# A change to a kernel

A Trainium2 kernel in Tile. Each change is traced through the code before it is run; then its result is given, and at the end why.

## The reference

~~~python
import numpy as np
def setup_inputs():
    batch, seq, d_model, r = 16, 512, 768, 16
    return {
        "x": np.random.randn(batch, seq, d_model).astype(np.float32),
        "A": np.random.randn(d_model, r).astype(np.float32) * 0.1,
        "B": np.random.randn(r, d_model).astype(np.float32) * 0.1,
        "scale": 0.5,
    }
def reference(x: np.ndarray, A: np.ndarray, B: np.ndarray, scale: float) -> np.ndarray:
    lora = np.matmul(np.matmul(x, A), B)
    return (x + scale * lora).astype(np.float32)
import numpy as _np_drawn
_drawn = setup_inputs
def setup_inputs():
    _np_drawn.random.seed(5108608)
    return _drawn()
~~~

## The kernel

This version passes the check below.

~~~python
from contextlib import ExitStack
import concourse.bass as bass
import concourse.tile as tile
from concourse import bass_utils, mybir
from concourse.bass import ds, ts
from concourse._compat import with_exitstack
MM_DT = mybir.dt.float16
PARTS = [8, 8, 16, 16, 16]
GROUP = 8
SUB = 4
APART = 4
SETS, SET = 3, 4
@with_exitstack
def kernel_body(
    ctx: ExitStack,
    tc: tile.TileContext,
    x: bass.AP,
    A: bass.AP,
    B: bass.AP,
    scale: bass.AP,
    out: bass.AP,
):
    nc = tc.nc
    fp32 = mybir.dt.float32
    P = 128
    Q = 32
    NQ = P // Q
    x2 = x.flatten_outer_dims()
    out2 = out.flatten_outer_dims()
    T, D = x2.shape
    R = A.shape[1]
    NC = D // 64
    NG = sum(PARTS) // GROUP
    PAIRS = GROUP // 2
    assert sum(PARTS) * P == T and NG * GROUP == sum(PARTS)
    sc = float(scale)
    def sb(name, shape, dtype):
        return nc.alloc_sbuf_tensor(name, shape, dtype).ap()
    def ps(name, shape):
        return nc.alloc_psum_tensor(name, shape, fp32).ap()
    ROOM = sum(PARTS[:-1])
    x_all = sb("x_sb", [P, ROOM, D], fp32)
    a_rows = sb("a_rows", [P, 64 * R], fp32)
    a_t = sb("a_t", [P, 2, R, Q], fp32)
    w_one = sb("w_one", [Q, NC, 2, R], MM_DT)
    b_rows = sb("b_rows", [P, D], fp32)
    b_half = sb("b_half", [P, D], MM_DT)
    pick = sb("pick", [P, NQ, Q], MM_DT)
    w_bd = sb("w_bd", [P, NC, 2, P], MM_DT)
    b_mm = sb("b_mm", [P, D], MM_DT)
    xn = sb("xn", [P, GROUP, D], MM_DT)
    xt = sb("xt", [P, GROUP, D], MM_DT)
    y_bd = sb("y_bd", [P, GROUP, P], MM_DT)
    lora = [ps(f"lora_ps{i}", [P, 2, D]) for i in range(2)]
    y_ps = ps("ps_yt", [P, GROUP, Q])
    sems = []
    def sem(name):
        sems.append(nc.alloc_semaphore(name))
        return sems[-1]
    parts = []
    where = []
    tok = 0
    for i, S in enumerate(PARTS):
        parts.append(tok)
        where += [(i, s) for s in range(S)]
        tok += S * P
    def memory(t2, i, s, n):
        S = PARTS[i]
        return t2[ds(parts[i], S * P), :].rearrange("(p s) d -> p s d", s=S)[:, ds(s, n), :]
    def held(i, s, n):
        return tiles(where.index((i, s)), n)
    def tiles(t, n):
        return x_all[:, ds(t % ROOM, n), :]
    LOADS = [
        (0, 0, 2), (0, 2, 6), (1, 0, 8), (2, 0, 8), (2, 8, 8), (3, 0, 16), (4, 0, 8), (4, 8, 8)
    ]
    s_load = [sem(f"s_load{k}") for k in range(len(LOADS))]
    def load_of(t):
        i, s = where[t]
        return next(k for k, ld in enumerate(LOADS) if ld[0] == i and ld[1] <= s < ld[1] + ld[2])
    assert SETS * SET == NC
    s_a, s_b = sem("s_a"), sem("s_b")
    s_ready, s_brows, s_pick = sem("s_ready"), sem("s_brows"), sem("s_pick")
    s_w, s_bh, s_bp, s_bm = sem("s_w"), sem("s_bh"), sem("s_bp"), sem("s_bm")
    s_first, s_narrow, s_turned, s_taken = sem("s_first"), sem("s_narrow"), sem("s_turned"), sem("s_taken")
    s_y, s_spread, s_lora = sem("s_y"), sem("s_spread"), sem("s_lora")
    s_free = [sem(f"s_free{p}") for p in range(PAIRS)]
    s_out0, s_out1, s_raise = sem("s_out0"), sem("s_out1"), sem("s_raise")
    s_sum, s_out = sem("s_sum"), sem("s_out")
    MMS = 2 * NC
    STORES = [(0, 0, 8), (1, 0, 8), (2, 0, 16), (3, 0, 16), (4, 0, 16)]
    STORED = [where.index((i, s + n - 1)) // GROUP for i, s, n in STORES]
    section = ExitStack()
    section.enter_context(tc.tile_critical(no_gpsimd_drain=True))
    def on_sync(e):
        def load(k):
            ld = LOADS[k]
            e.dma_start(out=held(*ld), in_=memory(x2, *ld)).then_inc(s_load[k], 16)
        def summed(k):
            e.wait_ge(s_sum, k + 1)
            if STORED[k] + 1 < NG:
                e.sem_inc(s_free[PAIRS - 1], 1)
        def store(k, done):
            st = STORES[k]
            e.dma_start(out=memory(out2, *st), in_=held(*st)).then_inc(done, 16)
        load(0)
        load(1)
        e.wait_ge(s_ready, 1)
        blocks = A.rearrange("(c e) r -> c (e r)", e=64)
        for c in range(SETS):
            e.dma_start(
                out=a_rows[c : SET * SET : SET, :], in_=blocks[ds(c * SET, SET), :]
            ).then_inc(s_a, 16)
        e.wait_ge(s_brows, 1)
        e.dma_start(out=b_rows[0 : R * APART : APART, :], in_=B).then_inc(s_b, 16)
        for k in range(2, len(LOADS) - 2):
            load(k)
        for p in range(2, PAIRS):
            e.sem_inc(s_free[p], 1)
        summed(0)
        summed(1)
        e.wait_ge(s_lora, 2 * PAIRS + 2)
        store(0, s_out0)
        store(1, s_out1)
        e.wait_ge(s_out0, 16)
        load(len(LOADS) - 2)
        e.wait_ge(s_out1, 16)
        load(len(LOADS) - 1)
        for k in range(2, len(STORES)):
            summed(k)
            if k == 2:
                e.wait_ge(s_raise, 6)
            store(k, s_out)
    here = set()
    def narrowed(e, copy, g, first, n=SUB):
        t = g * GROUP + first
        for k in dict.fromkeys(load_of(t + k) for k in range(n)):
            if (e, k) not in here:
                here.add((e, k))
                e.wait_ge(s_load[k], 16)
        if g:
            e.wait_ge(s_taken, g)
        ins = copy(out=xn[:, ds(first, n), :], in_=tiles(t, n))
        ins.then_inc(s_narrow if g else s_first if first else s_a, 1)
    def on_gpsimd(e):
        e.memset(a_rows[0:Q], 0.0).then_inc(s_ready, 1)
        e.memset(b_rows, 0.0).then_inc(s_brows, 1)
        e.memset(pick, 0.0).then_inc(s_pick, 1)
        e.memset(w_bd.rearrange("p c k m -> p (c k m)").bitcast(fp32), 0.0)
        e.memset(y_bd.rearrange("p s m -> p (s m)").bitcast(fp32), 0.0).then_inc(s_ready, 1)
        e.wait_ge(s_pick, 1)
        e.affine_select(
            out=pick, in_=pick, compare_op=mybir.AluOpType.not_equal, fill=1.0, base=0,
            pattern=[[0, NQ], [-APART, Q]], channel_multiplier=1,
        ).then_inc(s_pick, 1)
        narrowed(e, e.tensor_copy, 0, 0, SUB // 2)
        e.wait_ge(s_pick, 2)
        e.wait_ge(s_b, 16)
        e.tensor_copy(out=b_half, in_=b_rows).then_inc(s_bh, 1)
        e.wait_ge(s_ready, 3)
        e.tensor_copy(
            out=w_one.rearrange("i (c e) k r -> i c e (k r)", c=SETS),
            in_=a_t[0:Q].rearrange("i k r (e c) -> i c e (k r)", c=SET)[:, 0:SETS, 0:SET, :],
        ).then_inc(s_w, 1)
        e.wait_ge(s_w, 1)
        for b in range(NQ):
            e.tensor_copy(
                out=w_bd[ds(b * Q, Q), :, :, ds(b * Q, R)], in_=w_one
            ).then_inc(s_w, 1)
            e.wait_ge(s_w, b + 2)
        for g in range(1, NG):
            narrowed(e, e.tensor_copy, g, SUB)
    def on_scalar(e):
        narrowed(e, e.copy, 0, SUB // 2, SUB // 2)
        narrowed(e, e.copy, 0, SUB)
        e.wait_ge(s_bp, 1)
        e.copy(out=b_mm, in_=lora[0][:, 0, :]).then_inc(s_bm, 1)
        for g in range(NG):
            if g + 1 < NG:
                narrowed(e, e.copy, g + 1, 0)
            e.wait_ge(s_y, g + 1)
            for b in range(NQ):
                q = ds(b * Q, Q)
                last = e.mul(out=y_bd[q, :, q], in_=y_ps[q, :, :], mul=sc)
            last.then_inc(s_spread, 1)
    def on_vector(e):
        e.wait_ge(s_a, SETS * 16 + 1)
        e.transpose(
            out=a_t[0:Q].rearrange("i k r c -> i (k r) c"),
            in_=a_rows[0:Q].rearrange("c (i k r) -> c (k r) i", k=2, r=R),
        ).then_inc(s_ready, 1)
        def turned(first, n):
            ts = [v[:, ds(first, n), :].bitcast(fp32) for v in (xt, xn)]
            return e.transpose(out=ts[0], in_=ts[1])
        def summed(g, p):
            xs = tiles(g * GROUP + 2 * p, 2)
            e.wait_ge(s_lora, g * PAIRS + p + 1)
            ins = e.tensor_tensor(out=xs, in0=xs, in1=lora[p % 2], op=mybir.AluOpType.add)
            if p + 1 == PAIRS and g in STORED:
                ins.then_inc(s_sum, 1)
            elif g + 1 < NG or p + 2 < PAIRS:
                ins.then_inc(s_free[p], 1)
        for h in range(2):
            e.wait_ge(s_first, h + 1)
            ins = turned(h * SUB, SUB)
        ins.then_inc(s_turned, 1)
        for g in range(NG):
            if g + 1 < NG:
                e.wait_ge(s_y, g + 1)
                e.wait_ge(s_narrow, 2 * (g + 1))
                turned(0, GROUP).then_inc(s_turned, 1)
            for p in range(PAIRS):
                summed(g, p)
    def on_tensor(e):
        xv = xt.rearrange("p s (c j k) -> p s c j k", c=NC, k=2)
        def projected(first, last):
            for m in range(first, last):
                c, k = divmod(m, 2)
                mm = e.matmul(
                    y_ps, w_bd[:, c, k, :], xv[:, :, c, :, k],
                    start=(m == 0), stop=(m == MMS - 1),
                )
                if m == 0:
                    mm.then_inc(s_turned, -1)
                if m == 1:
                    mm.then_inc(s_taken, 1)
                if m == MMS - 1:
                    mm.then_inc(s_y, 1)
        def raised(p):
            if p == 0:
                e.wait_ge(s_spread, 1)
            free = s_free[(p + 2) % PAIRS]
            e.wait_ge(free, 1)
            t = lora[p % 2]
            mms = []
            for k in range(2):
                for n0, w in ((0, 512), (512, 256)) if k == 0 else ((0, 256), (256, 512)):
                    mms.append(e.matmul(
                        t[:, k, ds(n0, w)], y_bd[:, 2 * p + k, :], b_mm[:, ds(n0, w)],
                        start=True, stop=True,
                    ))
            if p == 0:
                mms[0].then_inc(s_raise, 1)
                mms[2].then_inc(s_spread, -1)
            mms[1].then_inc(free, -1)
            mms[-1].then_inc(s_lora, 1)
        e.wait_ge(s_pick, 2)
        e.wait_ge(s_bh, 1)
        for n0, w in ((0, 512), (512, 256)):
            last = e.matmul(
                lora[0][:, 0, ds(n0, w)], pick.rearrange("p b r -> p (b r)"),
                b_half[:, ds(n0, w)], start=True, stop=True,
            )
        last.then_inc(s_bp, 1)
        e.wait_ge(s_w, 1 + NQ)
        e.wait_ge(s_turned, 1)
        projected(0, MMS)
        e.wait_ge(s_bm, 1)
        with e.Fori(0, NG - 1):
            raised(0)
            raised(1)
            e.wait_ge(s_turned, 1)
            projected(0, MMS // 2)
            raised(2)
            raised(3)
            projected(MMS // 2, MMS)
        for p in range(PAIRS):
            raised(p)
    on_sync(nc.sync)
    on_gpsimd(nc.gpsimd)
    on_scalar(nc.scalar)
    on_vector(nc.vector)
    on_tensor(nc.tensor)
    nums = [s.num for s in sems]
    assert nums == list(range(nums[0], nums[0] + len(nums))) and sems[-2:] == [s_sum, s_out]
    nc.gpsimd.wait_ge(s_sum, len(STORED))
    nc.gpsimd.sem_clear(range(nums[0], s_sum.num))
    nc.gpsimd.wait_ge(s_out, (len(STORES) - 2) * 16)
    nc.gpsimd.sem_clear(range(s_sum.num, s_out.num + 1))
    section.close()
_INS = ['x', 'A', 'B', 'scale']
_OUTS = [((16, 512, 768), 'float32')]
_NUMBERS = {'scale': 0.5}
def kernel(**inputs):
    import numpy as _np
    import concourse.bacc as _bacc
    import concourse.tile as _tile
    from concourse import mybir as _mybir
    from concourse.bass_utils import run_bass_kernel_spmd as _run
    nc = _bacc.Bacc("TRN2", target_bir_lowering=False, num_devices=1)
    arrays, args = {}, []
    for name in _INS:
        if name in _NUMBERS:
            args.append(_NUMBERS[name])
            continue
        a = _np.ascontiguousarray(inputs[name])
        if a.dtype.kind in "iu":
            a = a.astype(_np.int64)
        arrays[f"in_{name}_dram"] = a
        args.append(nc.dram_tensor(f"in_{name}_dram", a.shape, _mybir.dt.from_np(a.dtype), kind="ExternalInput").ap())
    for i, (shape, dtype) in enumerate(_OUTS):
        dt = _mybir.dt.from_np(_np.dtype(dtype))
        args.append(nc.dram_tensor(f"out_{i}_dram", shape, dt, kind="ExternalOutput").ap())
    with _tile.TileContext(nc) as tc:
        kernel_body(tc, *args)
    r = _run(nc, [arrays], core_ids=[0])
    got = tuple(r.results[0][f"out_{i}_dram"] for i in range(len(_OUTS)))
    return got[0]
~~~

## The check

Each version is built for the chip and then run in the instruction-level simulator with its race detector on. The run must end, and the outputs must be finite and agree with the reference within bounds. A version can fail by a data race, a semaphore race, a deadlock, NaN or inf, wrong values, a read of memory that it has not written, or a refusal by the build. The simulator fills memory that was never written with NaN and refuses most reads of bytes that still belong to an earlier tile. Tile gives a tile its slot at its first write; tiles of one tag take their slots in the order in which the code first writes them, while other ready work may be reordered; a deadlock over slots is found when the kernel is built. The race detector takes semaphore waits and drains, with what follows from them, as order. Queue order serves between TensorE's matmuls and transposes, except in the row-tile case below; on another engine it does not order a compute instruction's write after an earlier compute instruction's read, whatever the distance. It also counts as data races, when nothing orders them, two engines on one PSUM bank and 32-partition quadrant, reads included; two matmuls from different row tiles of one tiling mode into one bank and quadrant; and two Pool instructions in which different Q7 cores both read or both write the same 16 partitions, the cores being counted from each operand's start partition. A wait on an engine's compute instruction covers its earlier compute instructions. Most reads of SBUF or PSUM bytes last written under another tensor's name are refused, padding included.

## Change 1, to the kernel above

~~~diff
--- before.py
+++ after.py
@@ -90,8 +90,11 @@
     MMS = 2 * NC
     STORES = [(0, 0, 8), (1, 0, 8), (2, 0, 16), (3, 0, 16), (4, 0, 16)]
     STORED = [where.index((i, s + n - 1)) // GROUP for i, s, n in STORES]
+    ld = LOADS[0]
+    first = nc.sync.dma_start(out=held(*ld), in_=memory(x2, *ld))
     section = ExitStack()
-    section.enter_context(tc.tile_critical(no_gpsimd_drain=True))
+    mark = section.enter_context(tc.tile_critical(no_gpsimd_drain=True))
+    tc.declare_no_dep(mark, first.ins, reason="the section waits for the load itself")
     def on_sync(e):
         def load(k):
             ld = LOADS[k]
@@ -103,7 +106,6 @@
         def store(k, done):
             st = STORES[k]
             e.dma_start(out=memory(out2, *st), in_=held(*st)).then_inc(done, 16)
-        load(0)
         load(1)
         e.wait_ge(s_ready, 1)
         blocks = A.rearrange("(c e) r -> c (e r)", e=64)
~~~

### Trace

1. Hunk one adds, before the critical section, `first = nc.sync.dma_start(out=held(*ld), in_=memory(x2, *ld))` for `LOADS[0] = (0, 0, 2)`: it writes `x_all[:, 0:2, :]` and carries no `.then_inc`. It also binds the section as `mark` and calls `tc.declare_no_dep(mark, first.ins, ...)`. Hunk two removes `load(0)` from `on_sync`, which was the DMA that did `.then_inc(s_load[0], 16)`.

2. Names. `ld` and `first` are new at function level. `load` binds its own local `ld`; `load_of` has `ld` inside a generator expression. `narrowed(e, copy, g, first, n)` has `first` as a parameter, as do `turned` and `projected`. `held` calls `tiles(where.index((0, 0)), 2)`, giving `x_all[:, 0:2, :]`; `memory` gives `x2[0:1024]` rearranged to `[128, 2, 768]`. Both are shaped `[128, 2, 768]` fp32, legal for a sync queue DMA. The names close harmlessly.

3. Who increments `s_load[0]` now? The list `s_load = [sem(f"s_load{k}") ...]` still allocates eight. In `on_sync` the calls are `load(1)`, `load(k)` for `range(2, len(LOADS) - 2)` = 2..5, then `load(6)` and `load(7)`. None is `load(0)`. The new DMA has no `then_inc(s_load[0], 16)`. No other line adds to `s_load[0]`.

4. Who waits on `s_load[0]`? In `narrowed(e, e.tensor_copy, 0, 0, SUB // 2)` on GpSimd: t = 0, n = 2, so tiles 0 and 1. `load_of(0)`: `where[0] = (0, 0)`, and `ld[1] <= s < ld[1] + ld[2]` is 0 <= 0 < 2, so k = 0. `load_of(1)` is also 0. The set is {0}, and `(e, 0)` is not in `here`, so `e.wait_ge(s_load[0], 16)` is emitted. Scalar's first call is first = 2, tiles 2 and 3, load 1, so it does not wait on load 0.

5. Could the section itself provide the wait or the increment? The reason string says "the section waits for the load itself", which is the wait of step 4 on `s_load[0]`. Tile generates semaphores for an instruction outside the critical section, from its own set; it does not know that `s_load[0]`, allocated by `nc.alloc_semaphore`, should be raised by this DMA. The increment is only what the code attaches, and nothing is attached. `declare_no_dep` would further drop the edge between the section and the load.

6. Follow the value. `s_load[0]` stays 0, so GpSimd stops at `wait_ge(s_load[0], 16)` after the `affine_select`. Already issued: the memsets, so `s_ready` reaches 2, `s_brows` 1, `s_pick` 2. Vector waits `s_a >= SETS * 16 + 1` = 49: three DMAs give 48, and the +1 comes from `ins.then_inc(... s_a, 1)` with g = 0, first = 0, which is the GpSimd copy after the stuck wait. So Vector stops. Tensor waits `s_bh >= 1`, which GpSimd gives later; it stops. Scalar does its two copies into `xn`, raising `s_first` to 2, then waits `s_bp`, from Tensor; it stops. Sync issues `load(1)` through `load(5)`, then `summed(0)` waits `s_sum >= 1` from Vector; it stops. All five engines wait, with no outstanding increment.

7. Would something else be met before this? The build might dislike the argument order or the type returned by `tile_critical`; `mark` is used as an instruction, and the printed lines do not show what `enter_context` yields. The Trainium skill does not settle either point. A race on `x_all[:, 0:2, :]` between the DMA write and the GpSimd read cannot come first, since that read sits behind the wait that never passes. The final `sem_clear` calls sit behind `s_sum >= 5` and are never reached.

8. Other places: `mark` has no other use; the DMA's Tile-side completion semaphore touches no kernel semaphore, and the assert that `nums` are consecutive reads numbers allocated before it, unaffected.

9. Ranking: the missing increment of `s_load[0]` is certain on every schedule and stalls all engines, whether found when the build checks the section or when the simulator stops. A refusal of `declare_no_dep` by the build is possible but unsupported by the lines. The forecast is a hang at `e.wait_ge(s_load[0], 16)` on GpSimd.

Verdict before the run: it deadlocks (chance of passing: 4 in 100).

### Result

The version deadlocked.

~~~text
DeadlockException: Deadlock detected!
simulate(): machine quiescent with 14 timeline(s) still parked — deadlock:
  The program has branches, so an instruction said to be still to come may never run.
  Core 0: PL is stuck at I-101 (TensorCopy, kernel.py:145): s_load0 (Sem100) is 0 and must be >= 16. Nothing found on this core adds to it.
  Core 0: DVE is stuck at I-202 (StreamTranspose, kernel.py:190): s_a (Sem108) is 48 and must be >= 49. PL I-101 (TensorCopy, kernel.py:145) would add 1, but PL is stuck at it.
  Core 0: PE is stuck at I-294 (Matmult, kernel.py:252): s_bh (Sem114) is 0 and must be >= 1. PL I-104 (TensorCopy, kernel.py:161) would add 1, but comes 2 instructions after I-101, where PL is stuck.
  Core 0: ACT is stuck at I-140 (TensorCopy, kern
~~~

## Trying a fix

Steps 3 and 6 found it: s_load0 (Sem100) is 0 against 16, with PL stuck at I-101, and DVE, PE and likely ACT, where the message is cut, behind it. The moved load must itself add 16 to s_load[0].

~~~diff
--- before.py
+++ after.py
@@ -93,4 +93,5 @@
     ld = LOADS[0]
     first = nc.sync.dma_start(out=held(*ld), in_=memory(x2, *ld))
+    first.then_inc(s_load[0], 16)
     section = ExitStack()
     mark = section.enter_context(tc.tile_critical(no_gpsimd_drain=True))
~~~

The load stays ahead of the section and now raises s_load[0] to 16, so the GpSimd copy passes after the data has landed, and s_a reaches 49. The clear of s_load[0] stays behind s_sum, hence behind that wait. The main risk is that Tile gives this DMA a completion semaphore of its own and the build refuses a second update, or that declare_no_dep is refused; no printed line excludes either. Chance of passing: 66 in 100.

The patched version was refused by the build.

~~~text
AssertionError: I-55: the kernel's semaphore updates (s_load0) are all that bass accepts on this instruction, which leaves Tile no room for the update it orders the instruction by. Put the kernel's then_inc on a later instruction.
  line 307, in kernel: with _tile.TileContext(nc) as tc:
~~~

### A second try, on top of the first

The first try named the right missing increment, but its patch fell short: the build refuses I-55 before anything runs. `first` is issued outside any critical section, so Tile orders it by an update of its own, while `first.then_inc(s_load[0], 16)` already takes all the updates that the instruction accepts. Inside the section the kernel's DMAs carry `then_inc` without this conflict, as `load(1)` does. With Tile's edge to the section cancelled, nothing printed shows that moving the increment alone would prove that the data landed. One repair is to let the early load carry only the kernel's update. A small critical section of its own, ahead of the large one, does that. `declare_no_dep` then has no separately ordered load to name, and goes; GpSimd's wait for s_load[0] remains.

~~~diff
--- before.py
+++ after.py
@@ -92,9 +92,8 @@
     STORED = [where.index((i, s + n - 1)) // GROUP for i, s, n in STORES]
     ld = LOADS[0]
-    first = nc.sync.dma_start(out=held(*ld), in_=memory(x2, *ld))
-    first.then_inc(s_load[0], 16)
+    with tc.tile_critical(no_gpsimd_drain=True):
+        nc.sync.dma_start(out=held(*ld), in_=memory(x2, *ld)).then_inc(s_load[0], 16)
     section = ExitStack()
-    mark = section.enter_context(tc.tile_critical(no_gpsimd_drain=True))
-    tc.declare_no_dep(mark, first.ins, reason="the section waits for the load itself")
+    section.enter_context(tc.tile_critical(no_gpsimd_drain=True))
     def on_sync(e):
         def load(k):
~~~

In its own section the load should need no Tile update, so its single update raises s_load[0] to 16 and the GpSimd copy waits for the landed data. The later clear still follows that wait. Tile may order the second section after the first, which cannot close a cycle, because the first waits for nothing. The remaining risk is how two adjoining sections are joined at the build, which the printed lines do not show. Chance of passing: 77 in 100.

The patched version passed the check.

The run confirms that a load in its own section can carry the kernel's increment and precede the large section; the patched version was not run on a chip. It cures the fault. It gives up the `declare_no_dep` line, so Tile may order the second section after the first; whether that line could be kept is untested. The first try said that no printed line excludes a refusal of `declare_no_dep`. The deadlock message did: the simulator ran on change 1, so the build had accepted that call.

## Why change 1 failed

The deciding rule comes from the code and the first message: a wait on a hand-allocated semaphore needs an increment that the code attaches, and Tile's own tracking of an outside DMA supplies none. Before the change, `load(0)` inside the section attached it. The first try's refusal adds a second rule: an `nc.sync` DMA that Tile orders by its own update has no room for the kernel's. A chip would hang on change 1 as well, since no instruction raises that semaphore; not run.

The trace in hindsight. The forecast was right. Steps 3 and 4 decided it, and step 6's chain matches the message as far as it is printed. Step 5's remark on what `declare_no_dep` drops was a guess, and the deadlock does not depend on it. The first run settles step 7's doubt: the build accepted `mark` and the `declare_no_dep` call, since the simulator ran. The trace did not ask whether the outside DMA could carry the missing increment; the first try showed that it cannot. The patched version, with that load in a section of its own, passed. Step 6's account of sync at `summed(0)` agrees with the code, but the printed message does not show it.

To carry over. When a DMA is moved out of a hand-synchronised section, check that every wait on its semaphore still has an increment attached in the code, whatever the reason string claims, and that the DMA's new place leaves room for that increment beside Tile's own update.
